# A change to a kernel

A Trainium2 kernel in raw Bass. Each change is traced through the code before it is run; then its result is given, and at the end why.

## The inputs

From the reference program:

~~~python
D_MODEL = 1024
BATCH = 1
SEQ = 256
DEPTH = 2
HEAD_DIM = 64
Q_BLOCK = 128
ROPE_THETA = 10000.0
NORM_EPS = 1e-6
A_HEADS = 8
A_KV_HEADS = 2
IDX_HEADS = 4
IDX_DIM = 64
DSA_TOPK = 256
B_HEADS = 8
B_KV_HEADS = 2
SWA_WINDOW = 128
C_HEADS = 8
C_KV_HEADS = 2
CMP_STRIDE = 16
CMP_LEN = 2 * CMP_STRIDE
CMP_HIDDEN = 128
SLC_BLOCK = 64
SLC_TOPN = 16
NSA_WINDOW = 512
D_HEADS = 8
Q_LORA = 256
KV_LORA = 128
NOPE_DIM = 64
ROPE_DIM = 32
V_DIM = 64
N_EVEN = (DEPTH + 1) // 2
N_ODD = DEPTH // 2
AB_SPLITS = (A_HEADS * HEAD_DIM, A_KV_HEADS * HEAD_DIM, A_KV_HEADS * HEAD_DIM, IDX_HEADS * IDX_DIM, IDX_DIM, IDX_HEADS, A_HEADS * HEAD_DIM, B_HEADS * HEAD_DIM, B_KV_HEADS * HEAD_DIM, B_KV_HEADS * HEAD_DIM, B_HEADS * HEAD_DIM)
AB_COLS = sum(AB_SPLITS)
AB_WIDTH = (A_HEADS + B_HEADS) * HEAD_DIM
CD_SPLITS = (C_HEADS * HEAD_DIM,) + (C_KV_HEADS * HEAD_DIM,) * 6 + (C_HEADS * 3, C_HEADS * HEAD_DIM, Q_LORA, KV_LORA, ROPE_DIM, D_HEADS * V_DIM)
DEPTH_2 = 1
N_MOD = 6
def setup_inputs(seed=0):
    out = dict(first_inputs(seed))
    for name, value in second_inputs(seed + 1).items():
        if name != "x":
            out[name + "_2"] = value
    return out
def setup_inputs(seed=0):
    import zlib
    import numpy as np
    out = dict(_drawn_inputs(seed))
    spreads = {}
    factors = {'a_qk_norm': 8.0,
     'a_kidx_norm': 3.982,
     'b_qk_norm': 8.0,
     'b_sinks': 64.0,
     'cd_norm': 4.69,
     'c_q_norm': 8.0,
     'c_k_norm': 8.0,
     'c_cmp_pe': 4.367,
     'd_q_lat_norm': 8.0,
     'd_kv_lat_norm': 7.853,
     'd_nope_norm': 8.0,
     'd_rope_norm': 8.0,
     'norm1_g_2': 40.739,
     'lambda_q1_2': 8.0,
     'lambda_k1_2': 8.0,
     'lambda_q2_2': 3.318,
     'lambda_k2_2': 8.0,
     'subln_g_2': 200.0,
     'pool_scale_2': 4.389,
     'norm2_g_2': 24.718,
     'b_router_group_2': 44.443,
     'b_router_expert_2': 48.363,
     'final_g_2': 25.505}
    for name, (base, spread) in spreads.items():
        noise = np.random.default_rng([zlib.crc32(name.encode()), seed]).standard_normal(out[name].shape)
        drawn = base * np.exp(spread * noise) if base else spread * noise
        out[name] = jnp.asarray(drawn.astype(out[name].dtype))
    for name, factor in factors.items():
        out[name] = (out[name] * factor).astype(out[name].dtype)
    return out
~~~

## The kernel

This version passes the check below. Parts that the changes do not touch are left out, as marked.

~~~python
import math
from contextlib import ExitStack
import numpy as np
import concourse.bass as bass
from concourse import mybir
P = 128
D = 1024
SEQ = 256
NT = SEQ // P
KD = D // P
HD = 64
NEG = -1.0e30
REMOVED = -3.0e38
EPS = 1e-6
TOPK_ROUNDS = min(256, SEQ // 4) // 8
N_CMP = SEQ // 16 - 1
NE = 32
FC = 4
CAP = 64
SLOTS = 6
SLOT = 4096
# ... lines 22 to 27 left out
CD_ORDER = [*((f"qc{h}", 64 * h, 64) for h in PAIRS), ("ks", 768, 128), ("kw", 1024, 128), ("kr", 2200, 32),
# ... lines 29 to 31 left out
            ("zc", 1304, 512), ("zd", 2232, 512), ("gc", 1280, 24)]
# ... lines 33 to 36 left out
        at += n
    return out, at
AB, AB_N = columns(AB_ORDER)
CD, CD_N = columns(CD_ORDER)
CONST_SIZES = [("ident", P), ("cos64", NT * 64), ("sin64", NT * 64), ("cos32", NT * 32), ("sin32", NT * 32),
               ("ccos", 64), ("csin", 64), ("cosE", NT * 16), ("sinE", NT * 16), ("causal", P), ("band", P),
               ("cmpmask", NT * 16), ("rank", 8), ("before", P), ("iota", CAP)]
SMALL_SIZES = [("ab_col", KD), ("cd_col", KD), ("qlat_col", 2), ("kvlat_col", 1), ("gain_ab", 5 * 64),
               ("gain_cd", 3 * 64), ("gain_kc", 64), ("gain_kr", 32), ("gain_dq", 96), ("gain_dk", 64),
               ("sinks", 8), ("pe", 32), ("subln", 128), ("pool_scale", 512), ("b_router", 36), ("lambdas", 256),
               ("c_col", KD)]
def offsets(sizes):
    at, out = 0, {}
    for name, n in sizes:
        out[name] = (at, n)
        at += n
# ... lines 53 to 59 stand in the diff
ALL_UNITS = [u for part in UNITS for u in part]
U0 = [0, 8, 16, 20, 24]
def build(nc, x, ab_w, ab_out_w, cd_w, cmp_w1, cmp_w2, uq_w, ukv_w, cd_out_w, ada_w, ada_b, in_w, pool_mt, pool_w,
          router_w, out_w, norm_rows, gate_w, up_w, down_w, consts, smalls, out):
    F32, BF16, U8 = mybir.dt.float32, mybir.dt.bfloat16, mybir.dt.uint8
    ALU, ACT, AX = mybir.AluOpType, mybir.ActivationFunctionType, mybir.AxisListType
    ctx = ExitStack()
    with ctx:
        def sb(name, shape, dt=F32):
            return ctx.enter_context(nc.sbuf_tensor(name, shape, dt))
# ... lines 70 to 84 left out
        def upto(name, n):
            return sem(name), before_stage.get(name, 0) + n
        def sem(name):
            name = stage_of.get(name, name)
            if name not in made:
                made[name] = ctx.enter_context(nc.semaphore("s_" + name))
            return made[name]
        ring = [sb(f"ring{i}", [P, SLOT]) for i in range(SLOTS)]
        X = sb("X", [P, NT, D])
        hT = sb("hT", [P, KD, SEQ])
        Y = sb("Y", [P, NT, AB_N])
        MOD = sb("MOD", [P, 6, D])
        QT = sb("QT", [P, 16, SEQ])
        PB = sb("PB", [P, 2, 1024])
        PTB = sb("PTB", [P, 2, 2, 512])
# ... lines 100 to 104 left out
        dmask = sb("dmask", [P, NT, SEQ], BF16)
        st = sb("st", [P, 64])
        st2 = sb("st2", [P, 64])
        rs = sb("rs", [P, 64])
# ... lines 109 to 113 left out
        sk = sb("sk", [P, 24 * 4])
        top8 = sb("top8", [P, 8])
        tmp = sb("tmp", [P, 512])
# ... lines 117 to 123 stand in the diff
        share = sb("share", [P, P])
        RW = sb("RW", [P, KD, 36])
        cs = sb("cs", [P, 2, KD])
        WT = sb("WT", [P, NT, NE])
        bank = [ctx.enter_context(nc.psum_tensor(f"bank{i}", [P, 512], F32)) for i in range(8)]
# ... lines 129 to 132 left out
        def const(name, rows=P):
            a, n = CO[name]
            return C[0:rows, a:a + n]
        def small(name, rows=P):
            a, n = SM[name]
            return SMB[0:rows, a:a + n]
        ident = const("ident")
        scrA = PB[:, :, :].rearrange("p a n -> p (a n)")
        scrB = PTB[:, :, :, :].rearrange("p a b n -> p (a b n)")
        Dq = hT[:, :, :].rearrange("p k n -> p (k n)")[:, 0:1536].rearrange("p (t n) -> p t n", t=NT)
        mod_flat = MOD[:, :, :].rearrange("p a n -> p (a n)")
        Dk = mod_flat[:, 3584:5120].rearrange("p (t n) -> p t n", t=NT)
# ... lines 145 to 150 left out
        def part(a, n, k=1):
# ... lines 152 to 161 left out
        chunks = []
        def rows(w, k):
            return w.rearrange("(p k) n -> p k n", k=k)
        def add_cols(tag, w, total, k=KD):
            for c in range(-(-total // 512)):
                n = min(512, total - 512 * c)
                chunks.append((f"{tag}{c}", [(0, k * n, k, rows(w, k)[:, :, 512 * c:512 * c + n])],
                               (f"{tag}_mm", 2 * c + 2)))
        def add_ada(lo, hi):
            for c in range(lo, hi):
                chunks.append((f"ada{c}", [(0, SLOT, KD, rows(ada_w, KD)[:, :, 512 * c:512 * c + 512])],
                               ("ada_mm", c + 1)))
        add_cols("abin", ab_w, AB_N)
# ... lines 175 to 183 stand in the diff
        add_ada(7, 11)
        chunks.append(("pool", [(0, 2048, 8, pool_mt), (2048, 512, 4, pool_w), (2560, D, 1, norm_rows[:, 1:2])],
                       ("G_rows", 2)))
        add_ada(11, 12)
        add_cols("wout", out_w, D)
        index = {c[0]: i for i, c in enumerate(chunks)}
        NFRONT = len(chunks)
        E0 = NFRONT % SLOTS
        loads_of = [0] * SLOTS
        level = []
        for i, c in enumerate(chunks):
            loads_of[i % SLOTS] += 16 * len(c[1])
# ... lines 196 to 201 stand in the diff
        def eslot(j):
            return (E0 + j) % SLOTS
        def ada_during(u):
            return [u] if u < 7 else {U0[3]: [7], U0[3] + 1: [8], U0[3] + 2: [9], U0[3] + 3: [10, 11]}.get(u, [])
        block = ctx.enter_context(nc.Block())
        def score_of(u, h):
            kind, g, t = ALL_UNITS[u]
            K = SEQ if (t or kind == "E") else P
            b = 2 * (u % 2)
            if K == P:
# ... lines 212 to 214 left out
        def _(sp):
            sp.dma_start(X[:, :, :], x.rearrange("(t p) n -> p t n", p=P)).then_inc(sem("ld_x"), 16)
            for i, (name, parts, _) in enumerate(chunks):
# ... lines 218 to 223 left out
                for off, n, k, src in parts:
                    dst = ring[i % SLOTS][:, off:off + n].rearrange("p (k n) -> p k n", k=k)
                    sp.dma_start(dst, src).then_inc(sem(f"slot{i % SLOTS}"), 16)
# ... lines 227 to 229 left out
                if name == "win3":
                    sp.wait_ge(*upto("pv", U0[3]))
# ... lines 232 to 259 left out
            sp.dma_start(out.rearrange("(t p) n -> p t n", p=P), X[:, :, :]).then_inc(sem("st"), 16)
            sp.wait_ge(*upto("st", 16))
# ... lines 262 to 266 left out
        def _(pool):
            pool.memset(mhalf[:, :], -0.5).then_inc(sem("half"), 1)
            pool.wait_ge(*upto("half", 1))
            for n, (name, a, k) in enumerate(ROOTS):
                r = N_CMP if name == "kc" else P
                pool.wait_ge(*upto("ms", n + 1))
                pool.tensor_tensor(rs[0:r, a:a + k], st2[0:r, a:a + k], mhalf[0:r, a:a + k], ALU.pow)\
                    .then_inc(sem("root"), 1)
        @block.scalar
        def _(act):
            def sumsq(src, dst, name, scratch):
                act.activation(scratch, src, ACT.Square, accum_out=dst).then_inc(sem(name), 1)
# ... lines 279 to 303 left out
            def exp_unit(u):
                kind, g, t = ALL_UNITS[u]
                K = SEQ if (t or kind == "E") else P
# ... lines 307 to 309 left out
                scale = 96 ** -0.5 if kind == "D" else 0.125
# ... lines 311 to 314 left out
                if kind == "B":
                    act.activation(sk[:, 4 * u:4 * u + 4], sk[:, 4 * u:4 * u + 4], ACT.Exp).then_inc(sem("sinkexp"), 1)
            def evac_PT(u):
# ... lines 318 to 322 left out
                act.activation(PTB[:, u % 2, 1, :], bank[5][:, :], ACT.Copy).then_inc(sem("ptA"), 1)
            def attention(part, ada=lambda u: ()):
                lo, hi = U0[part], U0[part + 1]
                exp_unit(lo)
                exp_unit(lo + 1)
                for u in range(lo, hi):
                    evac_PT(u)
                    for c in ada(u):
                        act.wait_ge(*upto("ada_mm", c + 1))
                        act.activation(ada_p, bank[7][:, :], ACT.Copy).then_inc(sem("ada_p"), 1)
                    if u + 2 < hi:
                        exp_unit(u + 2)
# ... lines 335 to 337 left out
            act.activation(cs[:, 1, :], small("c_col"), ACT.Silu).then_inc(sem("c_e"), 1)
            evac_T("abx", KD, lambda j: hT[:, j, :], lambda j: SEQ, lambda j: SMB[:, j:j + 1])
            for c in evac_cols("abin", AB_N, 4):
                if c in (2, 4):
# ... lines 342 to 345 left out
                    act.activation(scrA[:, 0:1344], Y[:, t, 0:1344], ACT.Square).then_inc(sem("ab_sq"), 1)
            for t in range(NT):
                act.wait_ge(*upto("abin_Pa" if t == 0 else "abin_Pv", 6))
                z = Y[:, t, AB["za"]:AB["za"] + 1024]
                act.activation(z, z, ACT.Silu).then_inc(sem("ab_z"), 1)
# ... lines 351 to 355 left out
            attention(0, ada_during)
            evac_T("abm", KD, lambda j: hT[:, j, :], lambda j: SEQ)
            act.wait_ge(*upto("about_x", 4))
            norm_rows_of_x("cd")
            evac_T("cdx", KD, lambda j: hT[:, j, :], lambda j: SEQ,
                   lambda j: SMB[:, SM["cd_col"][0] + j:SM["cd_col"][0] + j + 1])
            for c in evac_cols("cdin", CD_N, 3):
                if c in (2, 4):
                    t = c // 4
                    if t == 1:
# ... lines 366 to 378 stand in the diff
                act.activation(Dk[:, 0, :].rearrange("p (h d) -> p h d", h=8)[:, 4 * half:4 * half + 4, 0:64],
                               b3[:, :, 0:64], ACT.Copy).then_inc(sem("d_a"), 1)
                act.activation(Dv[:, 0, 256 * half:256 * half + 256].rearrange("p (h d) -> p h d", h=4),
                               b3[:, :, 64:128], ACT.Copy).then_inc(sem("d_a"), 1)
            act.wait_ge(*upto("kc_raw", 1))
            act.activation(kcv[0:N_CMP, 2, :], kcv[0:N_CMP, 0, :], ACT.Square).then_inc(sem("kc_sq"), 1)
            act.wait_ge(*upto("uq_mm", 2))
            act.activation(Dq[:, 0, 0:512], bank[0][:, :], ACT.Copy).then_inc(sem("d_a"), 1)
# ... lines 387 to 404 stand in the diff
            for t in range(NT):
                act.wait_ge(*upto("c_shift", t + 1))
                if t == 1:
                    act.wait_ge(*upto("c_pv", 1))
                act.activation(scrA[:, 128 * t:128 * t + 128], scrA[:, 128 * t:128 * t + 128], ACT.Exp, scale=0.125)\
                   .then_inc(sem("c_exp"), 1)
                for half in range(2):
# ... lines 412 to 417 stand in the diff
                act.wait_ge(*upto("dq_T", j + 1))
                act.activation(QT[0:96, 2 * j:2 * j + 2, :], bank[4 + j % 4][0:96, :], ACT.Copy)\
                   .then_inc(sem("dq_Ta"), 1)
            attention(2)
            evac_T("cdm", KD, lambda j: hT[:, j, :], lambda j: SEQ)
# ... lines 423 to 426 left out
            evac_T("e1x", KD, lambda j: hT[:, j, :], lambda j: SEQ)
            for c in evac_cols("win", 2048):
                pass
            for j in range(0, 4, 2):
                act.wait_ge(*upto("eq_T", j + 1))
                act.activation(QT[:, 2 * j:2 * j + 2, :], bank[4 + j % 4][:, :], ACT.Copy).then_inc(sem("eq_Ta"), 1)
            attention(3, ada_during)
            act.wait_ge(*upto("post", U0[4]))
            for t in range(NT):
                act.activation(scrA[:, 512 * t:512 * t + 512], Y[:, t, 0:512], ACT.Square).then_inc(sem("esub_sq"), 1)
# ... lines 437 to 445 left out
            def silu_gates(e, first=False):
                for c in range(FC):
# ... lines 448 to 450 left out
                    act.activation(sig[:, c, :], bank[c][:, 0:SEQ], ACT.Silu).then_inc(sem("hid_e"), 1)
# ... lines 452 to 457 left out
            def gathered_silu(e, first=False):
# ... lines 459 to 461 left out
                act.activation(SIG, bank[1][:, 0:256], ACT.Silu).then_inc(sem("g_sig"), 1)
            def take_hidden(e, first=False):
# ... lines 464 to 466 left out
                act.activation(HG, bank[3][:, 0:256], ACT.Copy).then_inc(sem("g_hc"), 1)
# ... lines 468 to 496 left out
        def _(v):
            count = {}
            def go(ins, name):
                ins.then_inc(sem(name), 1)
                count[name] = count.get(name, 0) + 1
            def link(ins, name="dve"):
# ... lines 503 to 512 stand in the diff
                    if col is None:
                        go(v.tensor_copy(dst(j), bank[4 + j % 4][:, 0:cols(j)]), tag + "_Tv")
                    else:
                        go(v.tensor_scalar(dst(j), bank[4 + j % 4][:, 0:cols(j)], col(j), None, ALU.mult), tag + "_Tv")
# ... lines 517 to 541 left out
            def heads(ap, n, d=HD):
                return ap.rearrange("p (h d) -> p h d", h=n)
            def bc_heads(ap, n, d=HD, rws=P):
                return ap.unsqueeze(1).to_broadcast([rws, n, d])
            def bc_dim(ap, n, d=HD, rws=P):
                return ap.unsqueeze(2).to_broadcast([rws, n, d])
            def rope(z, n, cos, sin, dim, a, b, last, rws=P):
                hf = dim // 2
                go(v.tensor_tensor(a, z, bc_heads(cos, n, dim, rws), ALU.mult), "dve")
                go(v.tensor_tensor(b[:, :, 0:hf], z[:, :, hf:dim], bc_heads(sin[:, 0:hf], n, hf, rws), ALU.mult), "dve")
                link(v.tensor_tensor(b[:, :, hf:dim], z[:, :, 0:hf], bc_heads(sin[:, hf:dim], n, hf, rws), ALU.mult))
                if last:
                    go(v.tensor_tensor(z, a, b, ALU.add), last)
                else:
                    link(v.tensor_tensor(z, a, b, ALU.add))
            def tab(name, t, n):
                a, _ = CO[name]
                return C[:, a + t * n:a + t * n + n]
            def gain_heads(z, name, runs):
                at = 0
                for i, n in enumerate(runs):
                    part, g = heads(z[:, 64 * at:64 * (at + n)], n), small(name)[:, 64 * i:64 * i + 64]
# ... lines 564 to 566 left out
            def max_unit(u):
                kind, g, t = ALL_UNITS[u]
                K = SEQ if (t or kind == "E") else P
                v.wait_ge(*upto("score", u + 1))
                o = slice(4 * u, 4 * u + 4)
                scale = 96 ** -0.5 if kind == "D" else 0.125
# ... lines 573 to 585 left out
                else:
                    go(v.tensor_scalar(nmx[:, o], mx[:, o], -scale, None, ALU.mult), "nmx")
# ... lines 588 to 591 left out
                go(v.tensor_copy(PTB[:, u % 2, 0, :], bank[4][:, :]), "ptV")
            def post(u):
                kind, g, t = ALL_UNITS[u]
# ... lines 595 to 601 stand in the diff
                if kind in "SW":
                    j = 1 if kind == "S" else 2
                    gt = gates[:, t, 12 * g:12 * g + 12].rearrange("p (r j) -> p r j", j=3)[:, :, j]
# ... lines 605 to 608 left out
                if kind == "E":
                    link(v.tensor_tensor(heads(tmp[:, :], 4, 128), heads(bank[6][:, :], 4, 128),
                                         bc_dim(rc[:, o], 4, 128), ALU.mult))
                    link(v.tensor_tensor(Y[:, t, 256 * g:256 * g + 256], tmp[:, 0:256], tmp[:, 256:512], ALU.add), "post")
                    return
                link(v.tensor_tensor(heads(tmp[:, 0:256], 4), heads(bank[6][:, 0:256], 4), bc_dim(rc[:, o], 4), ALU.mult))
                if kind in "SW":
                    dst = Y[:, t, 256 * g:256 * g + 256]
# ... lines 617 to 626 left out
            def attention(part, between=None):
                lo, hi = U0[part], U0[part + 1]
                max_unit(lo)
                max_unit(lo + 1)
                for u in range(lo, hi):
                    evac_PT(u)
                    if u + 2 < hi:
                        max_unit(u + 2)
                    if between is not None:
                        between(u)
                    post(u)
            def ada(c):
# ... lines 639 to 641 left out
                link(v.tensor_tensor(cols, cols, bank[7][:, :], ALU.add), "ada_v")
            def ada_rows(u):
                for c in ada_during(u):
                    ada(c)
                    if c == 9:
                        arrived(v, "pool")
# ... lines 648 to 653 stand in the diff
            go(v.tensor_copy(identb[:, :], ident), "masks")
            go(v.tensor_copy(causb[:, :], const("causal")), "masks")
            go(v.tensor_copy(bandb[:, :], const("band")), "masks")
            evac_T("abx", KD, lambda j: hT[:, j, :], lambda j: SEQ, lambda j: SMB[:, j:j + 1])
            v.wait_ge(*upto("c_e", 1))
            go(v.tensor_copy(silu_c[:, :, :], cs[:, 1, :].unsqueeze(2).to_broadcast([P, KD, 32])), "silu_c")
            go(v.memset(share[:, :], 1 / 32), "silu_c")
            evac_cols("abin", AB_N, 4)
            for t in range(NT):
# ... lines 663 to 665 left out
                root(21, 1.0 / HD)
                z = heads(Y[:, t, 0:1344], 21)
                link(v.tensor_tensor(z, z, bc_dim(rs[:, 0:21], 21), ALU.mult))
                gain_heads(Y[:, t, 0:1344], "gain_ab", (8, 8, 2, 2, 1))
                rope(heads(Y[:, t, 0:1600], 25), 25, tab("cos64", t, 64), tab("sin64", t, 64), 64,
                     heads(scrA[:, 0:1600], 25), heads(scrB[:, 0:1600], 25), "ab_scr")
            v.wait_ge(*upto("ab_scr", 2))
            for t in range(NT):
                go(v.tensor_copy(tmp[:, P * t:P * t + P].rearrange("p (a d) -> p a d", a=2),
                                 Y[:, t, AB["ki"]:AB["ki"] + 64].unsqueeze(1).to_broadcast([P, 2, 64])), "ki2")
            for j in range(1, 7, 2):
# ... lines 677 to 687 stand in the diff
                    if h == 0:
                        link(v.tensor_scalar(work, src, 0.0, wi[:, 0:1], ALU.max, ALU.mult))
# ... lines 690 to 703 stand in the diff
            evac_T("cdx", KD, lambda j: hT[:, j, :], lambda j: SEQ,
                   lambda j: SMB[:, SM["cd_col"][0] + j:SM["cd_col"][0] + j + 1])
            evac_cols("cdin", CD_N, 3)
            for t in range(NT):
                v.wait_ge(*upto("cd_sq", t + 1))
                v.wait_ge(*upto("cdin_Pa" if t == 0 else "cdin_Pv", 3))
                go(v.tensor_reduce(st[:, 0:12], heads(scrA[:, 0:768], 12), AX.X, ALU.add), "dve")
                go(v.tensor_reduce(st[:, 12:13], scrA[:, 768:800], AX.X, ALU.add), "dve")
                go(v.tensor_reduce(st[:, 13:14], scrA[:, 800:1056], AX.X, ALU.add), "dve")
                link(v.tensor_reduce(st[:, 14:15], scrA[:, 1056:1184], AX.X, ALU.add))
                link(v.tensor_scalar(st[:, 12:13], st[:, 12:13], 64 / 32, None, ALU.mult))
# ... lines 715 to 720 left out
                kr = Y[:, t, CD["kr"]:CD["kr"] + 32]
# ... lines 722 to 739 left out
                                           None, ALU.mult), "cdq_Tv")
            v.wait_ge(*upto("cdq_Ta", 3))
            a = SM["kvlat_col"][0]
# ... lines 743 to 752 stand in the diff
            go(v.tensor_copy(kcv[0:N_CMP, 1, :], bank[2][0:N_CMP, 128:256]), "vc")
            v.wait_ge(*upto("kc_sq", 1))
            kc3 = heads(kcv[0:N_CMP, 0, :], 2)
            link(v.tensor_reduce(st[0:N_CMP, 0:2], heads(kcv[0:N_CMP, 2, :], 2), AX.X, ALU.add))
            root(2, 1.0 / HD, N_CMP)
            link(v.tensor_tensor(kc3, kc3, bc_dim(rs[0:N_CMP, 0:2], 2, 64, N_CMP), ALU.mult))
            link(v.tensor_tensor(kc3, kc3, bc_heads(small("gain_kc", N_CMP), 2, 64, N_CMP), ALU.mult))
            rope(kc3, 2, const("ccos", N_CMP), const("csin", N_CMP), 64, heads(tmp[0:N_CMP, 0:128], 2),
                 heads(tmp[0:N_CMP, 128:256], 2), "kc", N_CMP)
            v.wait_ge(*upto("kc_T", 1))
            go(v.tensor_copy(kcT[:, 0:N_CMP], bank[3][:, 0:N_CMP]), "kcT")
            v.wait_ge(*upto("uq_mm", 4))
            go(v.tensor_copy(Dq[:, 1, 0:512], bank[2][:, :]), "d_v")
            go(v.tensor_copy(Dq[:, 1, 512:768], bank[3][:, 0:256]), "d_v")
            for half in range(2):
                v.wait_ge(*upto("ukv_mm", half + 3))
                b3 = bank[6 + half][:, :].rearrange("p (h d) -> p h d", h=4)
# ... lines 770 to 792 stand in the diff
                v.wait_ge(*upto("cd_z", t + 1))
                link(v.tensor_scalar(gates[:, t, :], gates[:, t, :], 1.0, None, ALU.add))
                link(v.reciprocal(gates[:, t, :], gates[:, t, :]))
            cm = CO["cmpmask"][0]
            for t in range(NT):
                v.wait_ge(*upto("c_score", t + 1))
                pc = scrA[:, 128 * t:128 * t + 128].rearrange("p (h n) -> p h n", h=8)
                for g in range(2):
                    src = bank[2 * t + g][:, 0:64].rearrange("p (h n) -> p h n", h=4)
                    link(v.tensor_tensor(pc[:, 4 * g:4 * g + 4, 0:N_CMP], src[:, :, 0:N_CMP],
                                         bc_heads(C[:, cm + 16 * t:cm + 16 * t + N_CMP], 4, N_CMP), ALU.add))
                link(v.tensor_reduce(st[:, 0:8], pc[:, :, 0:N_CMP], AX.X, ALU.max))
                link(v.tensor_scalar(st[:, 0:8], st[:, 0:8], NEG * 1e-10, None, ALU.max))
                link(v.memset(pc[:, :, N_CMP:16], NEG))
                link(v.tensor_tensor(pc[:, :, 0:N_CMP], pc[:, :, 0:N_CMP], bc_dim(st[:, 0:8], 8, N_CMP), ALU.subtract), "c_shift")
                v.wait_ge(*upto("c_exp", t + 1))
                link(v.tensor_reduce(st[:, 8:16], pc[:, :, 0:N_CMP], AX.X, ALU.add))
                link(v.tensor_scalar(st[:, 8:16], st[:, 8:16], 1e-30, None, ALU.max))
                link(v.reciprocal(st[:, 16:24], st[:, 8:16]))
                link(v.tensor_tensor(st[:, 16:24], st[:, 16:24],
# ... lines 813 to 819 stand in the diff
            attention(2)
            evac_T("cdm", KD, lambda j: hT[:, j, :], lambda j: SEQ)
            add_x("cdout")
            a = SM["lambdas"][0]
            for i in range(2):
                link(v.tensor_tensor_reduce(tmp[:, 0:64], SMB[:, a + 128 * i:a + 128 * i + 64],
                                            SMB[:, a + 128 * i + 64:a + 128 * i + 128], 1.0, 0.0, ALU.mult, ALU.add,
# ... lines 827 to 829 left out
            link(v.tensor_scalar(lam[:, 5:6], lam[:, 4:5], LAMBDA_INIT, -1.0, ALU.add, ALU.mult))
# ... lines 831 to 866 left out
            rank = const("rank")
# ... lines 868 to 911 left out
            iota = const("iota")
            def dense_experts():
# ... lines 914 to 916 left out
                with v.Fori(0, NE) as e:
# ... lines 918 to 921 left out
                    for j in range(4):
                        t, c = j // 2, j % 2
                        a = yacc[t][:, 512 * c:512 * c + 512]
                        v.scalar_tensor_tensor(out=a, in0=bank[4 + j][:, :], scalar=WT[:, t, bass.ds(e, 1)], in1=a,
                                               op0=ALU.mult, op1=ALU.add).then_inc(sem("acc"), 1)
# ... lines 927 to 1009 left out
        def _(pe):
# ... lines 1011 to 1026 left out
            def project(tag, total, evac="Y"):
                for c in range(-(-total // 512)):
# ... lines 1029 to 1031 left out
                    for t in range(NT):
# ... lines 1033 to 1035 left out
                        for k in range(KD):
                            ins = pe.matmul(bank[j % 4][:, 0:n], hT[:, k, t * P:(t + 1) * P], w[:, k, :],
                                            start=(k == 0), stop=(k == KD - 1))
                        ins.then_inc(sem(tag + "_mm"), 1)
            def score_unit(u):
                kind, g, t = ALL_UNITS[u]
# ... lines 1042 to 1047 stand in the diff
                    if kind in "AB":
                        q, k = (0, 8) if kind == "A" else (4, 9)
                        lhs, rhs = QT[rows_, q + h, t * P:(t + 1) * P], QT[rows_, k, 0:K]
                    elif kind in "SW":
                        lhs, rhs = QT[rows_, h, t * P:(t + 1) * P], QT[rows_, 4 if kind == "S" else 5, 0:K]
                    elif kind == "D":
                        lhs, rhs = QT[0:96, 4 * g + h, t * P:(t + 1) * P], QT[0:96, 8 + 4 * g + h, 0:K]
                    else:
                        r = slice(64 * (h // 2), 64 * (h // 2) + 64)
                        lhs, rhs = QT[r, 2 * g + h % 2, t * P:(t + 1) * P], QT[r, 4 + 2 * g + h % 2, 0:K]
# ... lines 1058 to 1078 left out
            def finish_unit(u, hi, ada_chunks):
                kind, g, t = ALL_UNITS[u]
                nb = 2 if (t or kind == "E") else 1
                K = nb * P
# ... lines 1083 to 1107 left out
            def attention(part, ada_chunks=lambda u: ()):
                lo, hi = U0[part], U0[part + 1]
                score_unit(lo)
                score_unit(lo + 1)
                for u in range(lo, hi):
                    finish_unit(u, hi, ada_chunks(u))
# ... lines 1114 to 1143 left out
            for t in range(NT):
                K = P * (t + 1)
                for h in (0, 2, 1, 3):
                    r = slice(64 * (h % 2), 64 * (h % 2) + 64)
# ... lines 1148 to 1154 stand in the diff
            pe.wait_ge(*upto("post", U0[1]))
            transpose_rows("abm", AB["za"])
            project("about", D)
# ... lines 1158 to 1161 left out
            cq = CD["cq"]
            kinds = [pair(CD["qc0"], j) for j in range(4)] + [tr(CD["ks"]), tr(CD["kw"]), tr(CD["kc0"]), tr(CD["kc1"])]
            transposes("cdq", [sum(kinds[2 * i:2 * i + 2], []) for i in range(4)] + [tr(CD["ckv"])] +
                       [[Y[:, t, cq + k:cq + 256:2] for k in range(2) for t in range(NT)]])
            pe.wait_ge(*upto("cdq_Ta", 3))
# ... lines 1167 to 1182 stand in the diff
                for half in range(2):
# ... lines 1184 to 1194 stand in the diff
            def latent_queries(t):
                for b, cols in ((2 * t, slice(0, 512)), (2 * t + 1, slice(512, 768))):
                    for k in range(2):
# ... lines 1198 to 1202 left out
            pe.transpose(bank[3][:, 0:N_CMP], kcv[0:N_CMP, 0, :], ident[0:N_CMP, 0:N_CMP]).then_inc(sem("kc_T"), 1)
# ... lines 1204 to 1207 left out
            pe.wait_ge(*upto("d_v", 6))
# ... lines 1209 to 1215 left out
            for t in range(NT):
# ... lines 1217 to 1219 left out
                for half in range(2):
                    for h in range(4):
                        a = P * t + 64 * half + 16 * h
                        ins = pe.transpose(bank[4 + half][0:N_CMP, h * P:(h + 1) * P], scrA[:, a:a + N_CMP], ident)
# ... lines 1224 to 1227 left out
                for h in range(8):
                    ins = pe.matmul(bank[6][:, 64 * h:64 * h + 64], scrB[0:N_CMP, P * h:P * h + P],
                                    kcv[0:N_CMP, 1, 64 * (h // 4):64 * (h // 4) + 64], start=True, stop=True)
                ins.then_inc(sem("c_pv"), 1)
            pe.wait_ge(*upto("c_done", 2))
# ... lines 1233 to 1238 stand in the diff
            attention(2)
            pe.wait_ge(*upto("post", U0[3]))
            transpose_rows("cdm", CD["zc"])
# ... lines 1242 to 1305 left out
            before = const("before")
            pe.matmul(bank[2][:, 0:NE], before, MK[:, 0, :], start=True, stop=True).then_inc(sem("place"), 1)
# ... lines 1308 to 1409 left out
def shape_constants():
# ... lines 1411 to 1418 left out
    pos = np.arange(SEQ)
    c = {"ident": np.eye(P, dtype=f), "rank": np.broadcast_to(8.0 - np.arange(8), (P, 8))}
# ... lines 1421 to 1423 left out
    c["cos64"], c["sin64"], c["cos32"], c["sin32"] = tiles(c64), tiles(s64), tiles(c32), tiles(s32)
    c["cosE"], c["sinE"] = tiles(cE), tiles(sE)
    n = np.arange(N_CMP)
    cc, cs = tables(n * 16 + 31, 64, 10000.0)
    c["ccos"], c["csin"] = (np.concatenate([a, np.zeros((P - N_CMP, 64), f)]) for a in (cc, cs))
    q, k = np.arange(P)[:, None], np.arange(P)[None, :]
    c["before"] = np.where(q < k, 1.0, 0.0)
    c["iota"] = np.broadcast_to(np.arange(CAP), (P, CAP))
    c["causal"] = np.where(k > q, NEG, 0.0)
    c["band"] = np.where(k <= q, NEG, 0.0)
    m = np.zeros((SEQ, 16))
    m[:, :N_CMP] = np.where(n[None, :] * 16 + 31 > pos[:, None], NEG, 0.0)
    c["cmpmask"] = tiles(m)
    packed = np.concatenate([np.asarray(c[name], f) for name, _ in CONST_SIZES], axis=1)
    mt = np.zeros((P, NT * 4, SEQ), f)
    for g, w in enumerate((2, 4, 8, 16)):
        left = w // 2
        full = np.zeros((SEQ, SEQ))
# ... lines 1442 to 1448 left out
def kernel(**inputs):
# ... lines 1450 to 1457 left out
    w1 = a["c_cmp_w1"][0].reshape(2, 32, 64, 128).transpose(0, 2, 1, 3).reshape(P, 32, 128)
# ... lines 1459 to 1492 left out
~~~

## The check

Each version is built for the chip and then run in the instruction-level simulator with its race detector on. The run must end, and the outputs must be finite and agree with the reference within bounds. A version can fail by a data race, a semaphore race, a deadlock, NaN or inf, wrong values, a read of memory that it has not written, or a refusal by the build. The simulator fills memory that was never written with NaN and refuses most reads of bytes that still belong to an earlier tile.

## Change 1, to the kernel above

~~~diff
--- before.py
+++ after.py
@@ -53,7 +53,7 @@
     return out, at
 CO, CO_N = offsets(CONST_SIZES)
 SM, SM_N = offsets(SMALL_SIZES)
-UNITS = ([("A", g, t) for t in range(NT) for g in range(2)] + [("B", g, t) for t in range(NT) for g in range(2)],
+UNITS = ([("B", g, t) for t in range(NT) for g in range(2)] + [("A", g, t) for t in range(NT) for g in range(2)],
          [("S", g, t) for t in range(NT) for g in range(2)] + [("W", g, t) for t in range(NT) for g in range(2)],
          [("D", g, t) for t in range(NT) for g in range(2)],
          [("E", g, t) for t in range(NT) for g in range(2)])
@@ -117,7 +117,7 @@
         gates = sb("gates", [P, NT, 24])
         kcv = sb("kcv", [P, 3, 128])
         kcT = sb("kcT", [P, 16])
-        hcT = sb("hcT", [P, 2, 32])
+        hcT = sb("hcT", [P, 64])
         lam = sb("lam", [P, 8])
         rt = sb("rt", [P, 5, 36])
         silu_c = sb("silu_c", [P, KD, 32])
@@ -175,9 +175,10 @@
         add_ada(0, 7)
         add_cols("about", ab_out_w, D)
         add_cols("cdin", cd_w, CD_N)
-        chunks.append(("cmpw", [(0, SLOT, 32, cmp_w1)], ("cmp_hid", 2)))
+        chunks.append(("cmpw", [(0, SLOT, 32, cmp_w1)], ("cmp_hid", 1)))
         chunks.append(("lat", [(0, 1536, 2, rows(uq_w, 2)), (1536, 1024, 1, rows(ukv_w, 1)),
                                (2560, 128, 2, cmp_w2)], ("uq_mm", 4)))
+        chunks.append(("scratch", [], ("d_scr", 2)))
         add_cols("cdout", cd_out_w, D)
         chunks.append(("rows", [(0, D, 1, norm_rows[:, 0:1]), (D, D, 1, norm_rows[:, 2:3])], ("final_row", 1)))
         add_cols("win", in_w, 2048)
@@ -196,6 +197,8 @@
             level.append(loads_of[i % SLOTS])
         def weights(name):
             return ring[index[name] % SLOTS]
+        Dsq = weights("scratch")[:, 0:2560].rearrange("p (t n) -> p t n", t=NT)
+        Drope = [weights("scratch")[:, 2560 + 256 * i:2816 + 256 * i] for i in range(2)]
         def arrived(eng, name):
             i = index[name]
             eng.wait_ge(*upto(f"slot{i % SLOTS}", level[i]))
@@ -366,13 +369,18 @@
                         act.wait_ge(*upto("cd_scr", 1))
                     act.wait_ge(*upto("cdin_Pa" if t == 0 else "cdin_Pv", 3))
                     act.activation(scrA[:, 0:1184], Y[:, t, 0:1184], ACT.Square).then_inc(sem("cd_sq"), 1)
+            for t in range(NT):
+                act.wait_ge(*upto("cdin_Pa" if t == 0 else "cdin_Pv", 6))
+                z = Y[:, t, CD["zc"]:CD["zc"] + 1024]
+                act.activation(z, z, ACT.Silu).then_inc(sem("cd_z"), 1)
             for j in range(0, 5, 2):
                 act.wait_ge(*upto("cdq_T", j + 1))
                 act.activation(QT[:, 2 * j:2 * j + (2 if j < 4 else 1), :], bank[4 + j % 4][:, 0:512 if j < 4 else 256],
                                ACT.Copy).then_inc(sem("cdq_Ta"), 1)
-            for i in range(2):
-                act.wait_ge(*upto("cmp_hid", i + 1))
-                act.activation(hcT[:, i, 0:30], bank[i][:, 0:30], ACT.Silu).then_inc(sem("cmp_h"), 1)
+            act.wait_ge(*upto("cmp_hid", 1))
+            act.activation(tmp[:, 0:128], bank[0][:, 0:128], ACT.Copy).then_inc(sem("cmp_c"), 1)
+            act.wait_ge(*upto("cmp_t", 1))
+            act.activation(hcT[:, :], bank[1][:, 0:64], ACT.Silu).then_inc(sem("cmp_h"), 1)
             for half in range(2):
                 act.wait_ge(*upto("ukv_mm", half + 1))
                 b3 = bank[4 + half][:, :].rearrange("p (h d) -> p h d", h=4)
@@ -387,18 +395,6 @@
             act.activation(Dq[:, 0, 512:768], bank[1][:, 0:256], ACT.Copy).then_inc(sem("d_a"), 1)
             act.wait_ge(*upto("d_a", 6))
             for t in range(NT):
-                if t == 1:
-                    act.wait_ge(*upto("d_v", 6))
-                    act.wait_ge(*upto("d_scr", 1))
-                act.activation(scrA[:, 0:768], Dq[:, t, :], ACT.Square).then_inc(sem("d_sq"), 1)
-                act.activation(scrA[:, 768:1280].rearrange("p (h d) -> p h d", h=8),
-                               Dk[:, t, :].rearrange("p (h d) -> p h d", h=8)[:, :, 0:64], ACT.Square)\
-                   .then_inc(sem("d_sq"), 1)
-            for t in range(NT):
-                act.wait_ge(*upto("d_scr", 2))
-                z = Y[:, t, CD["zc"]:CD["zc"] + 1024]
-                act.activation(z, z, ACT.Silu).then_inc(sem("cd_z"), 1)
-            for t in range(NT):
                 act.wait_ge(*upto("gc", t + 1))
                 act.activation(gates[:, t, :], gates[:, t, :], ACT.Exp, scale=-1.0)\
                    .then_inc(sem("cd_ez"), 1)
@@ -412,6 +408,12 @@
                     act.wait_ge(*upto("c_T", 2 * t + half + 1))
                     act.activation(scrB[0:N_CMP, 512 * half:512 * half + 512], bank[4 + half][0:N_CMP, :], ACT.Copy)\
                        .then_inc(sem("c_Ta"), 1)
+            act.wait_ge(*upto("d_v", 6))
+            for t in range(NT):
+                act.activation(Dsq[:, t, 0:768], Dq[:, t, :], ACT.Square).then_inc(sem("d_sq"), 1)
+                act.activation(Dsq[:, t, 768:1280].rearrange("p (h d) -> p h d", h=8),
+                               Dk[:, t, :].rearrange("p (h d) -> p h d", h=8)[:, :, 0:64], ACT.Square)\
+                   .then_inc(sem("d_sq"), 1)
             act.wait_ge(*upto("c_done", 2))
             attention(1)
             for j in range(0, 8, 2):
@@ -503,10 +505,14 @@
                 go(ins, name)
                 v.wait_ge(*upto(name, count[name]))
             roots = [0]
-            def root(k, scale, rws=P):
+            def means(k, scale, rws=P):
                 go(v.tensor_scalar(st2[0:rws, 0:k], st[0:rws, 0:k], scale, EPS, ALU.mult, ALU.add), "ms")
+            def rooted():
                 roots[0] += 1
                 v.wait_ge(*upto("root", roots[0]))
+            def root(k, scale, rws=P):
+                means(k, scale, rws)
+                rooted()
             def evac_T(tag, n, dst, cols, col=None):
                 for j in range(1, n, 2):
                     v.wait_ge(*upto(tag + "_T", j + 1))
@@ -595,7 +601,7 @@
                 o = slice(4 * u, 4 * u + 4)
                 v.wait_ge(*upto("exp", 4 * u + 4))
                 if kind == "B":
-                    v.wait_ge(*upto("sinkexp", (u - 4) + 1))
+                    v.wait_ge(*upto("sinkexp", u + 1))
                     link(v.tensor_tensor(sm[:, o], sm[:, o], sk[:, o], ALU.add))
                 link(v.tensor_scalar(sm[:, o], sm[:, o], 1e-30, None, ALU.max))
                 link(v.reciprocal(rc[:, o], sm[:, o]))
@@ -648,6 +654,31 @@
                         link(v.scalar_tensor_tensor(out=MOD[:, 4, :], in0=MOD[:, 4, :], scalar=1.0,
                                                     in1=weights("pool")[:, 2560:2560 + D], op0=ALU.add, op1=ALU.mult),
                              "G_rows")
+            def latent_sums(t):
+                v.wait_ge(*upto("d_sq", 2 * t + 2))
+                sq = Dsq[:, t, 0:768].rearrange("p (h d) -> p h d", h=8)
+                go(v.tensor_reduce(st[:, 0:8], sq[:, :, 0:64], AX.X, ALU.add), "dve")
+                link(v.tensor_reduce(st[:, 8:16], sq[:, :, 64:96], AX.X, ALU.add))
+                go(v.tensor_reduce(st[:, 16:24], heads(Dsq[:, t, 768:1280], 8), AX.X, ALU.add), "dve")
+                link(v.tensor_scalar(st[:, 8:16], st[:, 8:16], 2.0, None, ALU.mult))
+                means(24, 1.0 / HD)
+            def latent_norm(t):
+                q3, k3 = heads(Dq[:, t, :], 8), heads(Dk[:, t, :], 8)
+                rooted()
+                go(v.tensor_tensor(q3[:, :, 0:64], q3[:, :, 0:64], bc_dim(rs[:, 0:8], 8), ALU.mult), "dve")
+                go(v.tensor_tensor(q3[:, :, 64:96], q3[:, :, 64:96], bc_dim(rs[:, 8:16], 8, 32), ALU.mult), "dve")
+                link(v.tensor_tensor(k3[:, :, 0:64], k3[:, :, 0:64], bc_dim(rs[:, 16:24], 8), ALU.mult))
+            def latent_rope(t):
+                q3, k3 = heads(Dq[:, t, :], 8), heads(Dk[:, t, :], 8)
+                go(v.tensor_tensor(q3, q3, bc_heads(small("gain_dq"), 8, 96), ALU.mult), "dve")
+                go(v.tensor_copy(k3[:, :, 64:96], bc_heads(Y[:, t, CD["kr"]:CD["kr"] + 32], 8, 32)), "dve")
+                link(v.tensor_tensor(k3[:, :, 0:64], k3[:, :, 0:64], bc_heads(small("gain_dk"), 8), ALU.mult))
+                rope(q3[:, :, 64:96], 8, tab("cos32", t, 32), tab("sin32", t, 32), 32,
+                     heads(Drope[0], 8), heads(Drope[1], 8), "d_scr")
+            def latents_during(u):
+                n = u - U0[1]
+                if n < 6:
+                    (latent_sums, latent_norm, latent_rope)[n % 3](n // 3)
             scale_x("ab")
             v.wait_ge(*upto("ld_s", 16))
             v.wait_ge(*upto("ld_c", 16))
@@ -677,11 +708,13 @@
                 v.wait_ge(*upto("abq_T", j + 1))
                 go(v.tensor_copy(QT[:, 2 * j:2 * j + 2, :], bank[4 + j % 4][:, :]), "abq_Tv")
             v.wait_ge(*upto("ab_z", NT))
+            def index_scores(t):
+                return hT[:, t, 0:P * (t + 1)]
             for t in range(NT):
                 K = P * (t + 1)
                 wi = Y[:, t, AB["wi"]:AB["wi"] + 4]
                 link(v.tensor_scalar(wi, wi, (64 * 4) ** -0.5, None, ALU.mult))
-                work, part = scrA[:, 0:K], scrB[:, 0:K]
+                work, part = index_scores(t), hT[:, 2, 0:K]
                 v.wait_ge(*upto("idx", t + 1))
                 for h in range(4):
                     src = bank[2 * t + h % 2][:, (h // 2) * SEQ:(h // 2) * SEQ + K]
@@ -690,14 +723,21 @@
                     else:
                         link(v.tensor_scalar(part, src, 0.0, wi[:, h:h + 1], ALU.max, ALU.mult))
                         link(v.tensor_tensor(work, work, part, ALU.add))
-                link(v.tensor_tensor(scrA[:, K - P:K], scrA[:, K - P:K], const("causal"), ALU.add), "idx_v")
-                for r in range(TOPK_ROUNDS):
-                    link(v.max(top8[:, :], work))
-                    link(v.match_replace(work, top8[:, :], work, REMOVED))
-                link(v.tensor_scalar(work, work, -2.0e38, NEG, ALU.is_gt, ALU.mult))
-                link(v.tensor_tensor(scrA[:, K - P:K], scrA[:, K - P:K], const("causal"), ALU.add))
-                link(v.tensor_copy(dmask[:, t, 0:K], work), "dmask")
-            attention(0, ada_rows)
+                link(v.tensor_tensor(work[:, K - P:K], work[:, K - P:K], const("causal"), ALU.add), "idx_v")
+            def topk_during(u):
+                if u < 4:
+                    t = u // 2
+                    work = index_scores(t)
+                    for r in range(TOPK_ROUNDS // 2):
+                        link(v.max(top8[:, :], work))
+                        link(v.match_replace(work, top8[:, :], work, REMOVED))
+                    if u % 2:
+                        K = P * (t + 1)
+                        link(v.tensor_scalar(work, work, -2.0e38, NEG, ALU.is_gt, ALU.mult))
+                        link(v.tensor_tensor(work[:, K - P:K], work[:, K - P:K], const("causal"), ALU.add))
+                        link(v.tensor_copy(dmask[:, t, 0:K], work), "dmask")
+                ada_rows(u)
+            attention(0, topk_during)
             evac_T("abm", KD, lambda j: hT[:, j, :], lambda j: SEQ)
             add_x("about")
             scale_x("cd")
@@ -743,10 +783,12 @@
             link(v.tensor_scalar(QT[:, 8, :], QT[:, 8, :], SMB[:, a:a + 1], None, ALU.mult), "kvlat")
             pe = small("pe")
             cin = QT[:, 6:8, :].rearrange("p g (n l) -> p g n l", l=16)
+            cmp_x = [scrB[:, 1024 * half:1024 * half + 544].rearrange("p (g n l) -> p g n l", g=2, l=16)
+                     for half in range(2)]
+            go(v.memset(cmp_x[1][:, :, 16, :], 0.0), "cmp_in")
             for half in range(2):
                 for g in range(2):
-                    dst = scrB[:, 1024 * half + 256 * g:1024 * half + 256 * g + 256].rearrange("p (n l) -> p n l", l=16)
-                    go(v.tensor_tensor(dst, cin[:, g], pe[:, 16 * half:16 * half + 16].unsqueeze(1)
+                    go(v.tensor_tensor(cmp_x[half][:, g, 0:16, :], cin[:, g], pe[:, 16 * half:16 * half + 16].unsqueeze(1)
                                        .to_broadcast([P, 16, 16]), ALU.add), "cmp_in")
             v.wait_ge(*upto("cmp_out", 1))
             go(v.tensor_copy(kcv[0:N_CMP, 0, :], bank[2][0:N_CMP, 0:128]), "kc_raw")
@@ -770,23 +812,6 @@
                 go(v.tensor_copy(heads(Dk[:, 1, :], 8)[:, 4 * half:4 * half + 4, 0:64], b3[:, :, 0:64]), "d_v")
                 go(v.tensor_copy(heads(Dv[:, 1, 256 * half:256 * half + 256], 4), b3[:, :, 64:128]), "d_v")
             for t in range(NT):
-                v.wait_ge(*upto("d_sq", 2 * t + 2))
-                sq = scrA[:, 0:768].rearrange("p (h d) -> p h d", h=8)
-                q3, k3 = heads(Dq[:, t, :], 8), heads(Dk[:, t, :], 8)
-                go(v.tensor_reduce(st[:, 0:8], sq[:, :, 0:64], AX.X, ALU.add), "dve")
-                link(v.tensor_reduce(st[:, 8:16], sq[:, :, 64:96], AX.X, ALU.add))
-                go(v.tensor_reduce(st[:, 16:24], heads(scrA[:, 768:1280], 8), AX.X, ALU.add), "dve")
-                link(v.tensor_scalar(st[:, 8:16], st[:, 8:16], 2.0, None, ALU.mult))
-                root(24, 1.0 / HD)
-                go(v.tensor_tensor(q3[:, :, 0:64], q3[:, :, 0:64], bc_dim(rs[:, 0:8], 8), ALU.mult), "dve")
-                go(v.tensor_tensor(q3[:, :, 64:96], q3[:, :, 64:96], bc_dim(rs[:, 8:16], 8, 32), ALU.mult), "dve")
-                link(v.tensor_tensor(k3[:, :, 0:64], k3[:, :, 0:64], bc_dim(rs[:, 16:24], 8), ALU.mult))
-                go(v.tensor_tensor(q3, q3, bc_heads(small("gain_dq"), 8, 96), ALU.mult), "dve")
-                go(v.tensor_copy(k3[:, :, 64:96], bc_heads(Y[:, t, CD["kr"]:CD["kr"] + 32], 8, 32)), "dve")
-                link(v.tensor_tensor(k3[:, :, 0:64], k3[:, :, 0:64], bc_heads(small("gain_dk"), 8), ALU.mult))
-                rope(q3[:, :, 64:96], 8, tab("cos32", t, 32), tab("sin32", t, 32), 32,
-                     heads(scrA[:, 0:256], 8), heads(scrB[:, 0:256], 8), "d_scr")
-            for t in range(NT):
                 go(v.tensor_scalar(gates[:, t, :], Y[:, t, CD["gc"]:CD["gc"] + 24], -80.0, None, ALU.max), "gc")
             for t in range(NT):
                 v.wait_ge(*upto("cd_ez", t + 1))
@@ -813,7 +838,7 @@
                                      gates[:, t, :].rearrange("p (h j) -> p h j", j=3)[:, :, 0], ALU.mult))
                 v.wait_ge(*upto("c_pv", t + 1))
                 link(v.tensor_tensor(heads(Y[:, t, 0:512], 8), heads(bank[6][:, :], 8), bc_dim(st[:, 16:24], 8), ALU.mult), "c_done")
-            attention(1)
+            attention(1, latents_during)
             for j in range(1, 8, 2):
                 v.wait_ge(*upto("dq_T", j + 1))
                 go(v.tensor_copy(QT[0:96, 2 * j:2 * j + 2, :], bank[4 + j % 4][0:96, :]), "dq_Tv")
@@ -1042,6 +1067,8 @@
                 K = SEQ if (t or kind == "E") else P
                 if u >= 2:
                     pe.wait_ge(*upto("exp", 4 * (u - 1)))
+                if kind == "A":
+                    pe.wait_ge(*upto("dmask", t + 1))
                 rows_ = slice(64 * g, 64 * g + 64)
                 for h in range(4):
                     dst = score_of(u, h)
@@ -1148,7 +1175,7 @@
                     ins = pe.matmul(bank[2 * t + h % 2][:, (h // 2) * SEQ:(h // 2) * SEQ + K],
                                     QT[r, 10 + h // 2, t * P:(t + 1) * P], QT[r, 12, 0:K], start=True, stop=True)
                 ins.then_inc(sem("idx"), 1)
-            pe.wait_ge(*upto("dmask", 2))
+            pe.wait_ge(*upto("idx_v", 2))
             pe.wait_ge(*upto("silu_c", 2))
             attention(0, ada_during)
             pe.wait_ge(*upto("ada_v", 7))
@@ -1167,16 +1194,17 @@
             pe.wait_ge(*upto("cdq_Tv", 4))
             pe.wait_ge(*upto("kvlat", 1))
             arrived(pe, "cmpw")
-            pe.wait_ge(*upto("cmp_in", 4))
+            pe.wait_ge(*upto("cmp_in", 5))
             w1 = weights("cmpw")[:, :].rearrange("p (l h) -> p l h", l=32)
-            cin = [scrB[:, 1024 * half:1024 * half + 512].rearrange("p (g n l) -> p g n l", g=2, l=16) for half in range(2)]
-            for i in range(2):
-                r = slice(64 * i, 64 * i + 64)
-                for l in range(32):
-                    half = l // 16
-                    ins = pe.matmul(bank[i][:, 0:30], w1[r, l, :], cin[half][r, :, half:half + N_CMP, l % 16],
-                                    start=(l == 0), stop=(l == 31))
-                ins.then_inc(sem("cmp_hid"), 1)
+            cin = [scrB[:, 1024 * half:1024 * half + 544].rearrange("p (g n l) -> p g n l", g=2, l=16) for half in range(2)]
+            for l in range(0, 32, 2):
+                half = l // 16
+                for odd in range(2):
+                    for i in range(2):
+                        r, o = slice(64 * i, 64 * i + 64), 64 * i + 32 * odd
+                        ins = pe.matmul(bank[0][o:o + 32, 0:128], cin[half][r, :, half:half + 16, l % 16 + odd],
+                                        w1[r, l + odd, :], start=(l == 0), stop=(l == 30))
+            ins.then_inc(sem("cmp_hid"), 1)
             arrived(pe, "lat")
             lat = weights("lat")
             for t in range(NT):
@@ -1184,11 +1212,18 @@
                     pe.matmul(bank[4 + 2 * t + half][:, :], QT[:, 8, t * P:(t + 1) * P],
                               lat[:, 1536 + 512 * half:2048 + 512 * half], start=True, stop=True)\
                       .then_inc(sem("ukv_mm"), 1)
-            pe.wait_ge(*upto("cmp_h", 2))
+            pe.wait_ge(*upto("cmp_c", 1))
+            for i in range(2):
+                for odd in range(2):
+                    r = slice(64 * i + 32 * odd, 64 * i + 32 * odd + 32)
+                    ins = pe.matmul(bank[1][:, 32 * i:32 * i + 32], tmp[r, 0:128], ident[r, r], start=(odd == 0),
+                                    stop=(odd == 1))
+            ins.then_inc(sem("cmp_t"), 1)
+            pe.wait_ge(*upto("cmp_h", 1))
             for i in range(2):
                 for g in range(2):
                     ins = pe.matmul(bank[2][0:N_CMP, 128 * i + 64 * g:128 * i + 64 * g + 64],
-                                    hcT[:, i, N_CMP * g:N_CMP * g + N_CMP], lat[:, 2560 + 64 * i:2624 + 64 * i],
+                                    hcT[:, 32 * i + 16 * g:32 * i + 16 * g + N_CMP], lat[:, 2560 + 64 * i:2624 + 64 * i],
                                     start=True, stop=True)
             ins.then_inc(sem("cmp_out"), 1)
             uq = lat[:, 0:1536].rearrange("p (k n) -> p k n", k=2)
@@ -1233,6 +1268,7 @@
             attention(1)
             pe.wait_ge(*upto("post", U0[2]))
             heads96 = [[src[:, t, 96 * h:96 * h + 96] for t in range(NT)] for src in (Dq, Dk) for h in range(8)]
+            pe.wait_ge(*upto("d_scr", 2))
             transposes("dq", [sum(heads96[2 * i:2 * i + 2], []) for i in range(8)])
             pe.wait_ge(*upto("dq_Ta", 4))
             pe.wait_ge(*upto("dq_Tv", 4))
~~~

### Trace

1. Hunks in order.
- `UNITS`: B becomes units 0-3 and A units 4-7; `U0` keeps its values.
- `hcT` goes from [P,2,32] to [P,64].
- Chunks: the `cmpw` release becomes `cmp_hid` 1, and an empty chunk `scratch` is released by `d_scr` 2. `Dsq` and `Drope` are views of its slot.
- ACT: `cd_z` moves earlier. The compression path becomes copy to `tmp`, then Silu of bank 1 (`cmp_c`, `cmp_t`, `cmp_h`). `d_sq` moves after the c loop.
- DVE: `root` is split into `means` and `rooted`; the sink wait becomes `u + 1`. The `latent_*` functions run between attention(1) units.
- DVE: index scores move from `scrA` to `hT`, and top-k runs between units 0-3. `cmp_x` is padded and memset (`cmp_in` 5); the old latent block is removed.
- PE: a `dmask` wait for A units, `idx_v` 2 instead of `dmask` 2, compression in bank 0 over four quadrants, a combine in bank 1, and a `d_scr` 2 wait.

2. Can the A order deadlock? Units 4,5 have t=0 and units 6,7 have t=1. Score 4 needs `dmask` 1, which DVE makes in `between(1)`. Within its turn for unit 1, DVE before that needs only the PT transposes of unit 1 and score 3. Score 5 again needs 1. Score 6 needs 2, made in `between(3)` after `max_unit(5)`, and that needs only score 5. The placement of `score_unit(u+2)` inside `finish_unit` is left out; with a two-unit lead no cycle forms.

3. Is top-k complete? `TOPK_ROUNDS` = min(256,64)//8 = 8, so 4 rounds run per unit. u=0,1 handle t=0 with K=128; u=2,3 handle t=1 with K=256. At u=1 and u=3 the threshold, the causal add and the copy to `dmask` follow, each linked.

4. Is `hT` free? The writes follow `idx`, which PE increments after the abin matmuls that read `hT`; the Trainium skill's TensorE page says matmuls complete in program order. The scores use hT[:,0,0:128] and hT[:,1,0:256], and the part uses hT[:,2]. The next foreign writer is the `abm` evacuation, behind `post` 8, and that post follows all top-k work. `scrA` is then free for exp: PE starts score 0 after `idx_v` 2, behind the ropes. The same wait covers DVE's reads of index banks 0-3 and the `masks` copies.

5. Sinks: unit u=0 is now the first B, so the `sinkexp` wait is 1, at u=3 it is 4. ACT increments once per B unit in that order. `sk` has 96 columns. The line that fills `sk` is left out.

6. Ring indices: abin 0-5, ada 6-12, about 13-14, cdin 15-20 (2744 columns), cmpw 21, lat 22, scratch 23, cdout 24-25, rows 26, win 27-30. Scratch is in slot 5, whose previous chunk is 17, cdin2. ACT first writes `Dsq` after `d_v` 6, long after PE finished cdin. The next load of slot 5 is chunk 29, win2, which must await `d_scr` 2, after the last read of `Dsq` and `Drope`. The SP lines holding that wait are left out. Extent: 2560 + 512 = 3072, below 4096. With no parts the level does not rise, so the count agrees. SP has issued cdout and rows before it stalls on win2, so attention(1) does not depend on it.

7. `cd_z` earlier: ACT waits `cdin_Pa` 6 or `cdin_Pv` 6, all six column chunks of the tile. DVE then works on the first 1184 columns of Y; z lies elsewhere. No cycle: the DVE evacuation does not wait for this Silu.

8. Latents: the new units are 8-15, n = 0..5 being sums, norm, rope for t=0 and then t=1. `means` writes `st2` and increments `ms`; Pool writes `rs`; `rooted` waits one unit later. No other `root` call lies between, so the ROOTS order kc, d0, d1 persists. `st` is last used in the c loop before a linked `c_done`. `kr` at 768-799 is clear of the posts' 0-511. `Dk` in MOD 3584-5119 is clear of ada 0-6, which ends at 3583. Squares: `d_v` 6 and the earlier `d_a` 6 order both tiles, and DVE normalises t only after `d_sq` 2t+2. PE transposes after `d_scr` 2.

9. Is the compression input written? View size 2·17·16 = 544 fits at offsets 0 and 1024. Half 1 reads n = 1..16; n = 16 is memset. Half 0 reads 0..15. Increments are 1 + 4 = 5, as PE waits. For l=14, odd reaches 15; l=16 starts half 1; l=30, odd=1 is 31.

10. Accumulation in bank 0: outputs start at 0, 32, 64, 96, each M=32, N=128. Each starts once at l=0, and the PSUM page makes the zero region bank × written quadrants, so the four open groups do not clear each other. The only increment is on the last matmul and PE completes in order. The stationary operand has 2×16 columns, matching 32.

11. Combine: tmp[r,0:128] with K=32 times a 32×32 identity gives [128,32]; odd=0 starts, odd=1 adds. i=1's start clears the bits of finished columns 0-31 but not their data, and columns 32-63 accumulate properly. `hcT` column 32i+16g+n matches the (g,n) order; column n=15 is finite and not used.

12. `tmp`: ACT writes after `cmp_hid`, itself after `cmp_in` 5. DVE next touches `tmp` in the kc rope, after `cmp_out`. Bank 0 is released by `cmp_c`, bank 1 by `cmp_h`, before the uq matmuls follow.

13. Do row tiles collide? Bank 0 takes row halves in different quadrants. Bank 1 takes four 32-row tiles into the same 128 partitions, and no wait separates them. The PSUM page says that two TensorE writes from different row tiles into one bank × quadrant can raise a collision on silicon. Queue order alone is not enough there. Whether the simulator models array-tile overlap is not settled by the code; PE order serialises the writes in program order. This remains the real exposure. Start partition 96 is among the legal tile starts.

14. `stage_of` and `before_stage` are left out, so a changed count of a staged name cannot be checked. The printed increments and waits agree on 1 for `cmp_hid`, `cmp_c`, `cmp_t`, `cmp_h`.

15. Weighing: no printed line gives a missing wait, stale read or wrong index. The riskiest new access is ACT's `Dsq` write in ring slot 5, closed by `d_v` 6 before it and the `("d_scr", 2)` release after it. The bank 1 combine across row tiles is the likeliest way to fail, as a bank conflict. A pass is forecast, with that doubt.

Verdict before the run: it passes the check (chance of passing: 72 in 100).

### Result

The version was refused by the build.

~~~text
AssertionError: matmul: the stationary operand (lhsT) lowers to [[2048, 64], [272, 2], [16, 16]], which must be a [K, M] pattern with exactly one free dimension (got 3 dims including the partition dim); slice or rearrange lhsT so its free dims merge (the compiler back end: "RHS AP can only have one free dimension")
  line 1526, in kernel: build(nc, **args)
  line 1034, in build: @block.tensor
  line 1205, in _: ins = pe.matmul(bank[0][o:o + 32, 0:128], cin[half][r, :, half:half + 16, l % 16 + odd],
~~~

## Trying a fix

The message refuses `lhsT` of the compression matmul because its pattern keeps two free dims, [272, 2] and [16, 16]. Behind the [2048, 64] partition dim, `cin[half][r, :, half:half + 16, l % 16 + odd]` takes 16 blocks at step 16 for each of two groups. The change pads each group to 17 blocks, so the group step is 17 * 16 = 272, whereas merging needs 16 * 16 = 256. The change also made this slice the stationary operand; before, `w1[r, l, :]` was stationary. A repair that keeps this slice stationary must supply 32 columns at one step without reading unwritten bytes. Packing both groups as blocks 0 to 31 with one zero block 32 does so: half 1 reads blocks 1 to 32. Its group 0 column 15 then reads group 1's block 0, but `hcT` uses only 15 columns per group. The writer and the reader must both take this layout.

~~~diff
--- before.py
+++ after.py
@@ -784,10 +784,10 @@
             pe = small("pe")
             cin = QT[:, 6:8, :].rearrange("p g (n l) -> p g n l", l=16)
-            cmp_x = [scrB[:, 1024 * half:1024 * half + 544].rearrange("p (g n l) -> p g n l", g=2, l=16)
+            cmp_x = [scrB[:, 1024 * half:1024 * half + 528].rearrange("p (m l) -> p m l", l=16)
                      for half in range(2)]
-            go(v.memset(cmp_x[1][:, :, 16, :], 0.0), "cmp_in")
+            go(v.memset(cmp_x[1][:, 32, :], 0.0), "cmp_in")
             for half in range(2):
                 for g in range(2):
-                    go(v.tensor_tensor(cmp_x[half][:, g, 0:16, :], cin[:, g], pe[:, 16 * half:16 * half + 16].unsqueeze(1)
+                    go(v.tensor_tensor(cmp_x[half][:, 16 * g:16 * g + 16, :], cin[:, g], pe[:, 16 * half:16 * half + 16].unsqueeze(1)
                                        .to_broadcast([P, 16, 16]), ALU.add), "cmp_in")
             v.wait_ge(*upto("cmp_out", 1))
@@ -1197,5 +1197,5 @@
             pe.wait_ge(*upto("cmp_in", 5))
             w1 = weights("cmpw")[:, :].rearrange("p (l h) -> p l h", l=32)
-            cin = [scrB[:, 1024 * half:1024 * half + 544].rearrange("p (g n l) -> p g n l", g=2, l=16) for half in range(2)]
+            cin = [scrB[:, 1024 * half:1024 * half + 528].rearrange("p (m l) -> p m l", l=16) for half in range(2)]
             for l in range(0, 32, 2):
                 half = l // 16
@@ -1203,5 +1203,5 @@
                     for i in range(2):
                         r, o = slice(64 * i, 64 * i + 64), 64 * i + 32 * odd
-                        ins = pe.matmul(bank[0][o:o + 32, 0:128], cin[half][r, :, half:half + 16, l % 16 + odd],
+                        ins = pe.matmul(bank[0][o:o + 32, 0:128], cin[half][r, half:half + 32, l % 16 + odd],
                                         w1[r, l + odd, :], start=(l == 0), stop=(l == 30))
             ins.then_inc(sem("cmp_hid"), 1)
~~~

The stationary slice now lowers to 64 partitions and one free dim of 32 elements at step 16. Blocks 0 to 32 need 528 columns; half 0 reads only written blocks, and half 1 ends on the zeroed one. `cmp_in` still counts five, and the used columns keep their order. The spare column mixes groups but stays finite. What remains is what the refusal hid: the tiled outputs in bank 0, the bank 1 combine across row tiles, and the left-out ring waits. Chance of passing: 77 in 100.

The patched version failed with a data race.

~~~text
PsumBankConflict: PSUM bank conflict (core 0): PE WRITE(bank1) and the earlier PE WRITE(bank1) both use PSUM bank 1, partitions 0-31, and nothing orders them: the earlier instruction is PE instruction #628 and engine PE is only synchronized with PE instructions through #623. PSUM collision: two Tensor Engine matmuls from different row tiles (stationary operands at SBUF partitions 0 and 32, tiling mode 32x128) write the same PSUM bank quadrant (partitions 0-127 and 0-127) without ordering. The PE array runs different row tiles of one tiling mode concurrently; on trn2 this is NRT error 1004 (PSUM_COLLISION) at 4 or more fp32 columns per matmul and silently wrong sums at 1-2 columns. Order the two with a semaphore wait, or put them on different banks. (neuron-cc's scheduler fences such pairs, in a pass concourse does not run; Tile serializes the accesses to each PSUM bank.)
[cut]
~~~

### A second try, on top of the first

The first fault is gone: the build accepts the packed stationary slice. A second fault, which the refusal hid and step 13 of the trace named as its exposure, now shows. The simulator stops at a PE write to bank 1 that nothing orders after instruction #628, with PE synchronised only through #623; the output is cut after that. In the combine, `tmp[r, 0:128]` starts at partitions 0, 32, 64 and 96, so each matmul is a 32x128 row tile, and all write partitions 0-127 of bank 1. The message names the pair at 0 and 32, which also accumulates on one sum. Queue order does not separate different row tiles of one tiling mode. A repair can use waits, separate banks or full-height operands. `tmp[:, 0:128]` against `ident[:, r]` selects the same 32 rows with a contraction over 128, so no row tiles remain and no semaphore is needed.

~~~diff
--- before.py
+++ after.py
@@ -1217,5 +1217,5 @@
                 for odd in range(2):
                     r = slice(64 * i + 32 * odd, 64 * i + 32 * odd + 32)
-                    ins = pe.matmul(bank[1][:, 32 * i:32 * i + 32], tmp[r, 0:128], ident[r, r], start=(odd == 0),
+                    ins = pe.matmul(bank[1][:, 32 * i:32 * i + 32], tmp[:, 0:128], ident[:, r], start=(odd == 0),
                                     stop=(odd == 1))
             ins.then_inc(sem("cmp_t"), 1)
~~~

All four bank 1 matmuls now use every row of the array, so their writes follow each other in program order. The ACT copy behind `cmp_c` wrote all 128 partitions of `tmp`, and the identity's zeros cancel the other rows while they are finite. Counts and space do not change. The bank 0 row tiles write disjoint quadrants. The risk left is a later fault in code that has not yet run, chiefly the latent work in the ring slot. Chance of passing: 82 in 100.

The patched version passed the check.

The run confirms the two patches together; the first alone reached a second fault, and the patched version was not run on a chip. They cure both faults for the check. The second drops only row tiling of the bank 1 combine. The second cause lists "separate banks" as a remedy, but the two `odd` halves accumulate into one sum, so splitting them would also need an add.

## Why change 1 failed

The build's message supplies the first rule: a stationary operand has exactly one free dimension. Before the change the strided slice was the moving operand and `w1[r, l, :]`, one contiguous run, was stationary.

The second rule is the one that the Trainium skill's PSUM page gives and step 13 cites: two matmuls from different row tiles of one tiling mode must not write one bank × quadrant unordered. Before the change the two row halves wrote `bank[i]`, one bank each, and there was no combine.

On a chip. The build refuses this version, so no program exists and nothing reaches a chip.

The trace in hindsight. Step 10 missed the first fault: "The stationary operand has 2×16 columns, matching 32." The count is right, but the step never formed the strides, although step 9 had already computed 2·17·16 = 544. Neither step asked whether the newly stationary slice may have a two-level pattern. The diff's own lines show the swap and the steps; the rule comes from the message.

Step 13 was right that the bank 1 combine is exposed, and it left open whether the simulator models the overlap. The run of the first try shows that it does. Its clause "PE order serialises the writes in program order" is false for different row tiles of one tiling mode, and step 11's "columns 32-63 accumulate properly" took that order for granted. Step 15 then said that no printed line gives a missing wait, against step 13's own "no wait separates them", and forecast a pass. Step 13's other finding, that bank 0 takes its row halves in different quadrants, holds: the patched version keeps those tiles and passes.

To carry over. When a change swaps a matmul's operands or pads a strided view, write the new stationary operand as [step, count] pairs and check that its free dims merge into one (outer step = inner step × inner count). When it slices operands by partition, check also that no two row tiles of one tiling mode write one PSUM bank and quadrant without a wait or an explicit drain.
